# A change to a kernel

A Trainium2 kernel in raw Bass. Each change is traced through the code before it is run; then its result is given, and at the end why.

## The inputs

From the reference program:

~~~python
D_MODEL = 1024
BATCH = 1
SEQ = 256
DEPTH = 2
ATT_HEADS = 8
ATT_HEAD_DIM = 64
ATT_WIDTH = ATT_HEADS * ATT_HEAD_DIM
MOBA_BLOCK = 256
MOBA_TOPK = 3
MOBA_Q_CHUNK = 32
RET_HEADS = 4
RET_HEAD_DIM = 128
RET_WIDTH = RET_HEADS * RET_HEAD_DIM
RET_CHUNK = 128
ROPE_BASE = 10000.0
IN_PROJ_WIDTH = 3 * ATT_WIDTH + 4 * RET_WIDTH
D_FF = 2816
N_EXPERTS = 8
TOP_K = 2
EXPERT_D_FF = 2816
MOE_GROUP = 128
EPS = 1e-6
HEAD_DIM = 64
BLOCK_Q = 128
ROPE_THETA = 10000.0
GRID_W = 64
N_EVEN = (DEPTH + 1) // 2
N_ODD = DEPTH // 2
GMLP_GROUPS = 8
GMLP_GROUP_DIM = 64
GMLP_CHUNK = 128
GMLP_WIDTH = GMLP_GROUPS * GMLP_GROUP_DIM
DIFF_HEADS = 4
DIFF_D = 64
DIFF_V = 2 * DIFF_D
MLA_HEADS = 8
MLA_Q_RANK = 256
MLA_KV_RANK = 128
MLA_NOPE = 64
MLA_ROPE = 32
MLA_V = 64
GQA_Q_HEADS = 8
GQA_KV_HEADS = 2
GQA_GROUP = GQA_Q_HEADS // GQA_KV_HEADS
GQA_DIM = 64
EVEN_IN = 2 * GMLP_WIDTH + 2 * DIFF_HEADS * 2 * DIFF_D + DIFF_HEADS * DIFF_V
EVEN_OUT = GMLP_WIDTH + DIFF_HEADS * DIFF_V
def setup_inputs(seed=0):
    out = dict(first_inputs(seed))
    for name, value in second_inputs(seed + 1).items():
        if name != "x":
            out[name + "_2"] = value
    return out
def setup_inputs(seed=0):
    import zlib
    import numpy as np
    out = dict(_drawn_inputs(seed))
    spreads = {}
    factors = {'ret_out_g': 3.069,
     'ffn1_norm_2': 5.212,
     'ffn2_norm_2': 6.627,
     'ev_norm_2': 3.275,
     'ev_sgu_norm_2': 8.0,
     'ev_b_s_2': 7.55,
     'ev_q_norm_2': 8.0,
     'ev_k_norm_2': 8.0,
     'ev_lam_q1_2': 57.346,
     'ev_lam_k1_2': 56.753,
     'ev_lam_q2_2': 8.0,
     'ev_lam_k2_2': 5.119,
     'ev_sub_norm_2': 23.388,
     'od_norm_2': 8.0,
     'od_cq_norm_2': 8.0,
     'od_ckv_norm_2': 8.0,
     'od_mla_q_norm_2': 8.0,
     'od_mla_k_norm_2': 8.0,
     'od_gqa_q_norm_2': 8.0,
     'od_gqa_k_norm_2': 8.0}
    for name, (base, spread) in spreads.items():
        noise = np.random.default_rng([zlib.crc32(name.encode()), seed]).standard_normal(out[name].shape)
        drawn = base * np.exp(spread * noise) if base else spread * noise
        out[name] = __import__('jax').numpy.asarray(drawn.astype(out[name].dtype))
    for name, factor in factors.items():
        out[name] = (out[name] * factor).astype(out[name].dtype)
    return out
~~~

## The kernel

This version passes the check below. Parts that the changes do not touch are left out, as marked.

~~~python
import numpy as np
import concourse.bass as bass
import concourse.mybir as mybir
from concourse.alu_op_type import AluOpType as ALU
F32 = mybir.dt.float32
F32R = mybir.dt.float32r
BF16 = mybir.dt.bfloat16
U32 = mybir.dt.uint32
ACTF = mybir.ActivationFunctionType
AX = mybir.AxisListType
ds = bass.ds
P = 128
S = 256
NT = S // P
D = 1024
KD = D // P
FF = 2816
STEP_F = 256
STEPS = FF // STEP_F
NE = 8
SLAB = 512
RAW, SPL = 12, 6
UNITS_GU, UNITS_D = 4, 2
FFN_UNITS = STEPS * (UNITS_GU + UNITS_D)
# ... lines 25 to 47 left out
class Engine:
    def __init__(self, nc, queue, name):
        self.q, self.sem, self.count, self.seen = queue, nc.alloc_semaphore(name), 0, {}
    def need(self, *marks):
        for sem, value in marks:
            if self.seen.get(sem.name, 0) < value:
                self.q.wait_ge(sem, value)
                self.seen[sem.name] = value
    def did(self, ins):
        ins.then_inc(self.sem, 1)
        self.count += 1
        return (self.sem, self.count)
    def run(self, marks, op, *args, **kw):
        self.need(*marks)
        return self.did(op(*args, **kw))
def program(nc, io, out):
    sp, act, pe, dve = nc.sync, nc.scalar, nc.tensor, nc.vector
    SP, ACT, PE, DVE, POOL = (Engine(nc, q, n) for q, n in ((sp, "sp_count"), (act, "act_count"), (pe, "pe_count"),
                                                            (dve, "dve_count"), (nc.gpsimd, "pool_count")))
    compute = (mybir.EngineType.Activation, mybir.EngineType.PE, mybir.EngineType.DVE)
    def sb(name, shape, dt=F32):
        return nc.alloc_sbuf_tensor(name, shape, dt)
    def over(name, shape, base, skip=0, dt=F32):
        return nc.alloc_sbuf_tensor_at(name, shape, dt, offset=base + skip)
    def sem(name):
        return nc.alloc_semaphore(name)
    raw = [sb(f"raw{i}", [P, 1024]) for i in range(RAW)]
    hi = [sb(f"hi{i}", [P, 1024], F32R) for i in range(SPL)]
    lo = [sb(f"lo{i}", [P, 1024], F32R) for i in range(SPL)]
    x = sb("x_res", [P, NT, D])
    gates = sb("gates", [P, 2, D])
    at_gates = nc.sbuf_base - 8192
    xn = sb("xn", [P, NT, D])
    at_xn = nc.sbuf_base - 8192
    aT = [sb("aT_hi", [P, KD, S], F32R), sb("aT_lo", [P, KD, S], F32R)]
    at = nc.sbuf_base
    at_aT = at - 16384
    proj = sb("proj", [P, NT, 3584])
    at_proj = at
    at = nc.sbuf_base
    qkT = sb("qkT", [P, 16, S])
    at_qkT = at
    at = nc.sbuf_base
    probs = sb("probs", [P, 2, NT * S])
    at_probs = at
    probsT = sb("probsT", [P, 2, NT * S])
    tables = sb("tables_sb", [P, sum(TABLES.values())])
    cols = sb("cols_sb", [P, P])
    rows = sb("rows", [P, sum(n for _, n in ROWS)])
    at_rows = nc.sbuf_base - 4 * sum(n for _, n in ROWS)
    acc_sum = [over(f"acc_sum{i}", [P, SLAB], at_rows + 2048 * i) for i in range(2)]
    small = sb("small", [P, 256])
    c_cols = sb("c_cols", [P, KD])
# ... lines 101 to 106 left out
    r_keep = sb("r_keep", [P, NT])
# ... lines 108 to 110 left out
    mod_rows = over("mod_rows", [P, 6 * D], at_proj)
    silu_g = over("silu_g", [P, NT, STEP_F], at_qkT, 8192)
    hid = over("hid", [P, NT, STEP_F], at_qkT, 10240)
    hidT = [over("hidT_hi", [P, 2 * S], at_qkT, 12288, F32R), over("hidT_lo", [P, 2 * S], at_qkT, 14336, F32R)]
    ada_slot = [over(f"ada_slot{i}", [P, 2, SLAB], at_qkT, 4096 * i) for i in range(2)]
    ada_sum = acc_sum
    vec_rows = over("vec_rows", [P, P], at_xn, 4096)
    bias_pieces = sb("bias_pieces", [32, P])
    rope_tmp = over("rope_tmp", [P, 2048], at_qkT, 8192)
    k_full = over("k_full", [P, NT, 768], at_gates)
    probs_d = over("probs_d", [P, 4, NT * S], at_gates)
    gqa_tmp = over("gqa_tmp", [P, 2048], at_gates)
# ... lines 123 to 128 stand in the diff
    top_idx = sb("top_idx", [P, NT, 8], U32)
    router = sb("router_sb", [P, KD, NE])
    router_g = sb("router_g", [P, KD, NE])
    router_b = sb("router_b", [P, NE])
    xn_split = [over("xn_hi", [P, NT, D], at_proj, 8192, F32R), over("xn_lo", [P, NT, D], at_proj, 16384, F32R)]
    onehot = over("onehot", [P, NT, 2, P], at_proj, 24576, F32R)
    onehotT = over("onehotT", [P, 2 * NT * P], at_proj, 26624, F32R)
    x_pair = over("x_pair", [P, KD, 2 * P], at_probs)
    ysum = over("ysum", [P, NT, D], at_qkT)
    y_split = [[over(f"y{z}_{part}", [P, D], (at_proj, at_xn)[z], 4096 * i, F32R) for i, part in enumerate(("hi", "lo"))]
               for z in range(2)]
    ones_sq = sb("ones_sq", [P, P])
# ... lines 141 to 145 left out
    hT_full = over("hT_full", [P, KD, S], at_probs)
    w_s = over("w_s", [P, 8, P], at_proj, 4 * 2560)
    w_sT = over("w_sT", [P, 8, P], at_proj, 4 * (3584 + 2560))
    weights_T = over("weights_T", [P, 4, NT * S], at_probs)
    final_g = over("final_g", [P, D], at_probs)
    xg = over("xg", [P, NT, D], at_proj)
    final_rows = sb("final_rows", [KD, P])
    final_cols = sb("final_cols", [P, KD])
    moe_y = sem("moe_y")
    psum = [nc.alloc_psum_tensor(f"bank{i}", [P, 512], F32) for i in range(8)]
# ... lines 156 to 172 left out
    def row(name):
        return rows[:, row_at[name]:row_at[name] + dict(ROWS)[name]]
    ident = table("ident")
# ... lines 176 to 182 left out
    raw_full = [sem(f"raw_full{i}") for i in range(RAW)]
    hi_done, lo_done, unit_free = sem("hi_done"), sem("lo_done"), sem("unit_free")
    stage_units = [36, FFN_UNITS, 36, NE * FFN_UNITS, 0, FFN_UNITS, 28, FFN_UNITS, FFN_UNITS, 23, FFN_UNITS]
    total = sum(stage_units)
    st = {"load": 0, "split": 0, "use": 0, "lap": 0, "sp_lap": 0, "acc": 0, "acc_load": 0}
# ... lines 188 to 197 left out
    def split_end(u):
        return raw_of(u) + 1
    def load(*parts):
        u, lap = st["load"], st["sp_lap"]
        st["load"] += 1
        slot = u % RAW
        if u >= RAW:
            sp.wait_ge(lo_done, u - RAW + 1 + 12 * lap)
            if whole_raw(u - RAW):
                sp.wait_ge(unit_free, whole_unit_of(u - RAW) + 1)
# ... lines 208 to 220 left out
    def acc_one():
# ... lines 222 to 234 left out
        dve.wait_ge(raw_full[r % RAW], 32 * (r // RAW + 1))
        for kk in range(2):
# ... lines 237 to 241 left out
            else:
                DVE.need(acc_mark[0])
                ins = dve.scalar_tensor_tensor(out=acc[:, :], in0=src, scalar=c, in1=acc[:, :], op0=ALU.mult, op1=ALU.add)
                if kk and (i >= 3 or j == 0):
                    ins.then_inc(lo_done, 4 if 0 < i < 4 and j == 0 else 1)
# ... lines 247 to 252 left out
        elif j == 3:
            acc_waiting.append((i, m))
# ... lines 255 to 264 left out
        part = (mod_cols if i < 3 else bias_cols)[:, c0:c0 + 4]
        m = DVE.run([cond_columns[i], *bias_mark], dve.tensor_tensor, mod_cols[:, c0:c0 + 4], psum[2][:, 4 * i:4 * i + 4], part, ALU.add)
        bank_mark[2] = (m,)
        return m
    def direct_unit(i, r):
        pe.wait_ge(raw_full[r % RAW], 32 * (r // RAW + 1))
# ... lines 271 to 290 left out
    def split_high():
        u, lap = st["split"], st["lap"]
# ... lines 293 to 298 left out
        act.wait_ge(raw_full[r % RAW], 32 * (r // RAW + 1) + 32 * lap)
        before = u - 2 * SPL if u - SPL in whole_units else u - SPL
        if before >= 0:
            act.wait_ge(unit_free, before + 1 + 12 * lap)
        src, high, low = parts_of(u)
        act.activation(high, src, ACTF.Copy).then_inc(hi_done, passed[0] + 1)
    def split_low():
        u, lap = st["split"] - 1, st["lap"]
# ... lines 307 to 311 left out
        dve.tensor_tensor(low, src, high.bitcast(F32), ALU.subtract).then_inc(lo_done, n)
# ... lines 313 to 317 left out
    def split_to(n):
        while st["split"] < min(n, total):
            split_one()
    def unit(u, k=2, width=512):
        return [s[u % SPL][:, 0:k * width].rearrange("p (k n) -> p k n", k=k) for s in (hi, lo)]
    def whole(u, k=2, width=512):
        r = raw_of(u)
        pe.wait_ge(raw_full[r % RAW], 32 * (r // RAW + 1))
# ... lines 326 to 336 left out
    bank_mark = [()] * 8
    def slab(width, evacuate, turned=None, kd=KD, left=aT):
# ... lines 339 to 341 left out
        for t in range(NT):
            PE.need(*bank_mark[t])
            for j in range(n_units):
                if t == 0:
                    pe.wait_ge(lo_done, split_end(u + j))
# ... lines 347 to 355 left out
                if t == NT - 1:
                    ins.then_inc(unit_free, 1)
            if t == 0:
                mark0 = PE.did(ins)
# ... lines 360 to 362 left out
        bank_mark[1] = evacuate(1, psum[1][:, 0:width], (unit_free, u + n_units))
    FRONT_ORDER = [(t, j) for t in range(NT) for j in range(4)]
    def front_slab(evacuate, turned, banks, order=FRONT_ORDER, behind=lambda t, j: None):
        u = st["use"]
        split_to(u + 4)
        seen = []
        for t, j in order:
# ... lines 370 to 377 left out
            if t == 1:
                ins.then_inc(unit_free, 1)
            elif j == 3:
                mark0 = PE.did(ins)
# ... lines 382 to 385 left out
        bank_mark[banks[1]] = evacuate(1, psum[banks[1]][:, :], (unit_free, u + 4))
    def slab_by_unit(width, evacuate, banks, hook, left=aT, kd=KD, marks=(), ahead=lambda j: None, splits=4):
# ... lines 388 to 391 left out
        for j in range(n_units):
            pe.wait_ge(lo_done, split_end(u + j))
            w = unit(u + j)
            for t in range(NT):
# ... lines 396 to 401 left out
                if t == 0 and j == n_units - 1:
                    mark0 = PE.did(ins)
            ins.then_inc(unit_free, 1)
# ... lines 405 to 413 left out
        for part in parts:
# ... lines 415 to 419 left out
        half, kp = i // 2, i % 2
        w = unit(u + i)
        for kk in range(2):
# ... lines 423 to 426 left out
    def out_first(left, marks, hook):
# ... lines 428 to 430 left out
        for i in range(4):
            pe.wait_ge(lo_done, split_end(u + i))
# ... lines 433 to 435 left out
            out_unit(u, i, 1, left, True, False).then_inc(unit_free, 1)
# ... lines 437 to 440 left out
    def out_second(left, marks, between=lambda: None, gate=None, inside=lambda i: None, ahead=3):
        u = st["use"]
        split_to(u + 4)
        for i in range(4):
            PE.need(*marks[0:2 * (i + 1)])
            pe.wait_ge(lo_done, split_end(u + i))
# ... lines 447 to 451 left out
        for half in range(2):
            bank_mark[4 + half] = gated_add(0, half, psum[4 + half][:, :], (mark00, mark01)[half], gate)
        for i in range(4):
            out_unit(u, i, 1, left, False, True).then_inc(unit_free, 1)
            inside(i)
        st["use"] += 4
        split_to(u + 4 + ahead)
        def add_second(half):
            bank_mark[6 + half] = gated_add(1, half, psum[6 + half][:, :], (unit_free, u + 2 * half + 2), gate)
        late.append(lambda: add_second(0))
        late.append(lambda: add_second(1))
    def turn_behind(turned):
        return lambda t, j: turn_second(turned) if (t, j) == (0, 1) else None
    def turn_second(turned):
        if turned and turned.get("second"):
            turned["marks"][1] = turned.pop("second")()
    class Events:
        def __init__(self, name):
# ... lines 470 to 476 stand in the diff
        front = turned and turned.get("full")
        for j in range(UNITS_GU):
            if t == 0 and not front:
                pe.wait_ge(lo_done, split_end(u + j) + 12 * lap)
            w = whole(u + j) if front else unit(u + j)
            for kk in range(2):
                k = 2 * j + kk
                if front:
                    PE.need(front[t][k])
                    ins = pe.matmul(psum[t][:, :], hT_full[:, k, t * P:(t + 1) * P], w[:, kk, :], start=k == 0, stop=k == KD - 1)
                    continue
                if turned:
                    PE.need(turned["marks"][t][k])
                ins = passes(psum[t][:, :], [a[:, k, t * P:(t + 1) * P] for a in aT],
                             [r[:, kk, :] for r in w], k == 0, k == KD - 1)
            if t == 1:
                ins.then_inc(unit_free, 1)
            elif j == UNITS_GU - 1:
                ins.then_inc(ffn["ev"].gu, 1)
            if t == 0 and turned and j == turned.get("at", 1):
                turn_second(turned)
    def silu_mul(t, u_end, g, lap, weight, scale=None):
        if t == 0:
            act.wait_ge(ffn["ev"].gu, g + 1 + 2 * lap)
        else:
            act.wait_ge(unit_free, u_end + 12 * lap)
        if g > 0:
            act.wait_ge(ffn["ev"].hid, 2 * (g - 1) + t + 1 + 4 * lap)
        act.activation(silu_g[:, t, :], psum[t][:, 0:STEP_F], ACTF.Silu,
                       scale=scale(t) if scale else 1.0).then_inc(ffn["ev"].silu, 1)
        dve.wait_ge(ffn["ev"].silu, 2 * g + t + 1 + 4 * lap)
        if g > 0:
            dve.wait_ge(ffn["ev"].turned, g + 2 * lap)
        up = psum[t][:, STEP_F:2 * STEP_F]
        weight = weight or scale
        if weight is None:
            ins = dve.tensor_tensor(hid[:, t, :], silu_g[:, t, :], up, ALU.mult)
        else:
# ... lines 515 to 540 stand in the diff
            for t in range(NT):
                for half in range(2):
                    ins = passes(psum[4 + 2 * t + half][:, :],
# ... lines 544 to 551 stand in the diff
            for half in range(2):
                ins = passes(psum[4 + 2 * t + half][:, :],
                             [a[:, f * S + t * P:f * S + (t + 1) * P] for a in hidT],
                             [r[:, half * SLAB:(half + 1) * SLAB] for r in w], False, last and f == 1)
            if t == 1:
                ins.then_inc(unit_free, 1)
        return ins
    def last_turn(g, t):
        bank = psum[(2, 0)[t]]
        pe.wait_ge(ffn["ev"].hid, 2 * g + t + 1)
        for f in range(2):
            ins = pe.transpose(bank[:, f * P:(f + 1) * P], hid[:, t, f * P:(f + 1) * P], ident)
        src = bank[:, 0:S].rearrange("p (f s) -> p f s", f=2)
        dst = [v[:, :].rearrange("p (f s) -> p f s", f=2)[:, :, t * P:(t + 1) * P] for v in hidT]
        if t == 0:
            h = ACT.run([PE.did(ins)], act.activation, dst[0], src, ACTF.Copy)
            return DVE.run([h], dve.tensor_tensor, dst[1], src, dst[0].bitcast(F32), ALU.subtract)
        ins.then_inc(ffn["ev"].turned, 1)
        act.wait_ge(ffn["ev"].turned, g + 1)
        act.activation(dst[0], src, ACTF.Copy).then_inc(ffn["ev"].hi, 1)
        dve.wait_ge(ffn["ev"].hi, g + 1)
        dve.tensor_tensor(dst[1], src, dst[0].bitcast(F32), ALU.subtract).then_inc(ffn["ev"].lo, 1)
        return (ffn["ev"].lo, g + 1)
    def pe_downs_last(u, g, end):
        pe.wait_ge(ffn["ev"].lo, g)
        pe_down_tile(u, 0, False)
        ready = [last_turn(g, 0)]
# ... lines 579 to 581 left out
        mark0 = PE.did(pe_down_tile(u + UNITS_D, 0, True))
# ... lines 583 to 595 left out
        base, lap = st["load"], st["sp_lap"]
# ... lines 597 to 603 left out
    def look_ahead(n):
        for _ in range(n):
            if st["split"] < total:
                split_one()
# ... lines 608 to 615 left out
    def ffn_steps(turned=None, weight=None, scale=None, final=False, aside=None, dense=False, behind=lambda: None, awake=0):
        begin, end = aside or (lambda *n: None, lambda *n: None)
        g0, u0, lap = ffn["g"], st["use"], st["lap"]
        rounds = (STEPS - 1) // 2
        head = 1
        looped = rounds - 1 - head
        def step(g, u, lap, n, i, last=False):
            pe_gate_up(0, u, g, lap)
            silu_mul(1, u, g - 1, lap, weight, scale)
            look_ahead(UNITS_D)
            pe_turn(g - 1, lap)
            hidT_split(u, g - 1, lap)
            end(n - 1, i)
            begin(n, i, 0)
            pe_gate_up(1, u, g, lap)
            silu_mul(0, None, g, lap, weight, scale)
            look_ahead(UNITS_GU)
            if not last:
                pe_down(u + UNITS_GU, g - 1, lap, n == 1)
                begin(n, i, 1)
        def round_of(g, u, lap, i, n=1, last=False):
            for b in range(2):
                step(g + b, u + b * (UNITS_GU + UNITS_D), lap, n + b, 2 * i, last and b == 1)
        pe_gate_up(0, u0, g0, lap, turned)
# ... lines 640 to 642 left out
        silu_mul(0, None, g0, lap, weight, scale)
        pe_gate_up(1, u0, g0, lap, turned)
        stay_awake(awake, 2)
        split_to(u0 + UNITS_GU + UNITS_GU)
        run_late()
        behind()
        if turned.get("full"):
            PE.need(*turned["marks"][0], *turned["marks"][1])
        g, u = g0 + 1, u0 + UNITS_GU
        round_of(g, u, lap, 0)
        g, u = g + 2, u + RAW
        split = st["split"]
        with nc.Fori(0, looped, engines=compute) as i:
            st["lap"] = lap + i
            round_of(g, u, lap + i, i, 1 + 2 * head)
        st["lap"], st["split"] = lap, split + RAW * looped
        g, u = g + 2 * looped, u + RAW * looped
        round_of(g, u, lap, 0, STEPS - 2, True)
        g, u = g + 2, u + RAW - UNITS_D
        silu_mul(1, u, g - 1, lap, weight, scale)
        def at_end():
            look_ahead(UNITS_D)
# ... lines 665 to 670 stand in the diff
        x_mark[t] = mark
        for half in halves:
            half_mark[t, half] = mark
    mod_marks = []
    mod_rest = []
    def fetch(name, marks, *copies, Q=ACT):
        landed = sem(name)
        Q.need(*marks)
        for dst, src in copies:
            Q.q.dma_start(dst, src).then_inc(landed, 16)
        return (landed, 16 * len(copies))
    def flat(name):
# ... lines 683 to 685 left out
    vectors_in = fetch("vectors_in", (), (vec_rows[0:c_at + KD, :], io["vectors"]), (ident, io["tables"][:, 0:P]), Q=SP)
    tables_in = (sem("tables_in"), 16)
    row_smalls = [(rows[:, row_at[n]:row_at[n] + k], flat(n).rearrange("(a n) -> a n", a=1).to_broadcast([P, k]))
                  for n, k in ROWS]
    rows_in = (sem("rows_in"), 16 * len(row_smalls))
    z = DVE.did(dve.memset(zeros[:, :], 0.0))
    DVE.did(dve.memset(ones_sq[:, :], 1.0))
# ... lines 693 to 699 left out
    bank_mark[3] = (m,)
# ... lines 701 to 704 left out
    def load_tables():
        nc.gpsimd.wait_ge(lo_done, COND_ACCS - 4)
# ... lines 707 to 713 left out
    def run_late(n=9):
        while late and n:
            late.pop(0)()
            n -= 1
# ... lines 718 to 747 left out
        for kk in (k, k + 1):
            a = op([m, *marks], hT_full[:, kk, t * P:(t + 1) * P], psum[b][:, (kk - ks.start) * P:(kk - ks.start + 1) * P],
                   gain(kk), bias(kk))
        bank_mark[b] = (a,)
# ... lines 752 to 755 left out
        return ACT.run(marks, act.activation, out, bank, ACTF.Identity, scale=gain, bias=bias)
# ... lines 757 to 759 left out
        part = pair_of(t, k)
        return ACT.run([mark], act.activation, part[1], part[0], ACTF.Copy)
    def lo_pair(t, k, mark):
        part = pair_of(t, k)
# ... lines 764 to 782 left out
        for half in range(2):
# ... lines 784 to 794 left out
    def normed_modulated(gain, bias, marks=(), awake=(0, 0)):
# ... lines 796 to 803 left out
        turned = scaled_turn(0)
# ... lines 805 to 807 left out
    def normed_plain(gain):
# ... lines 809 to 812 left out
        marks = [tile(0)[0], None]
        run_late()
        split_to(st["use"] + 4)
        def second():
# ... lines 817 to 819 left out
            turned["r"] = DVE.run([a], dve.reciprocal, r_keep[:, :], v)
            return done
        turned = {"marks": marks, "second": second}
        return turned
    def stay_awake(n, b):
        PE.need(*mask_in, *bank_mark[b])
        for _ in range(n):
            pe.matmul(psum[b][:, 0:P], mask_pair[0][:, :], mask_pair[0][:, :], start=True, stop=True)
    def gated_add(t, half, bank, mark, gate=None, factor=1.0, tmp=None):
        xs = x[:, t, half * SLAB:(half + 1) * SLAB]
        if gate is None:
            m = DVE.run([mark, x_mark[t]], dve.scalar_tensor_tensor, out=xs, in0=bank,
                        scalar=factor, in1=xs, op0=ALU.mult, op1=ALU.add)
        else:
            tmp = (tmp or xn)[:, t, half * SLAB:(half + 1) * SLAB]
            a = DVE.run([mark, *gates_mark], dve.tensor_tensor, tmp, bank,
                        gates[:, gate, half * SLAB:(half + 1) * SLAB], ALU.mult)
            m = DVE.run([a, x_mark[t]], dve.tensor_tensor, xs, xs, tmp, ALU.add)
        set_x(t, m, (half,))
        return (m,)
    def add_ffn(t, half, mark, gate=None, factor=1.0):
        b = 4 + 2 * t + half
        bank_mark[b] = gated_add(t, half, psum[b][:, :], mark, gate, factor)
    def dense_ffn(gate, up, down, turned, g=None, factor=1.0, aside=None, behind=lambda: None, awake=(0, 0)):
        final = st["use"] + FFN_UNITS == total
        ffn_load(gate, up, down)
# ... lines 846 to 856 stand in the diff
    def cols_of(w, c, k, c0=0):
        return w[k * P:(k + 2) * P, ds(c * STEP_F + c0, STEP_F)].rearrange("(k p) n -> p k n", p=P)
    def rows_of(w, c, f):
        return w[ds(c * STEP_F + f * P, P), :]
    mod_done = sem("mod_done")
    ada_full = [sem("ada_full0"), sem("ada_full1")]
    ada_steps, ada_added, ada_rows = sem("ada_steps"), sem("ada_added"), sem("ada_rows")
    ADA_SLABS = 6 * D // SLAB
    def load_ada(marks):
        pool = nc.gpsimd
        for m in marks:
            pool.wait_ge(*m)
        for n, (layer, c) in enumerate(FFN_SLABS):
# ... lines 870 to 879 left out
    def ada_sums(n, i, half, ks=None):
# ... lines 881 to 895 left out
    def ada_out(n, i=0):
        pe.wait_ge(ada_steps, 8 * n + 8 + 8 * i)
        acc = ada_sum[n % 2]
        if n in (0, STEPS - 3):
            pe.matmul(psum[3][:, :], ones_sq[:, :], acc[:, :], start=True, stop=True).then_inc(ada_added, 1)
# ... lines 901 to 908 left out
        act.activation(dst, src, ACTF.Copy).then_inc(ada_rows, 1)
# ... lines 910 to 917 left out
        bank_mark[5] = (m,)
        mod_marks[:] = [modulated_gain(1, 1, range(8), m)]
    bias_in, gates_in, bias_mark = [], [], []
    def fetch_bias(layer, marks, Q=ACT):
# ... lines 922 to 932 left out
        bank_mark[3] = tuple(bias_mark)
    def modulated_gain(layer, half, ks, mark):
        name = ("norm_mix_g", "norm_ffn_g")[half]
        at = col_at[name] + 8 * layer
# ... lines 937 to 939 left out
    def first_conditioning():
# ... lines 941 to 955 left out
        turned = [turn_tile(lambda k, t=t: xn[:, t, k * P:(k + 1) * P], [scaled[t]], EARLY_BANKS[t]) for t in range(NT)]
        ready = modulated_gain(0, 0, range(0, 4), add_slab(1))
# ... lines 958 to 963 left out
        def behind(t, j):
            if (t, j) == (0, 0):
                close_slab(3)
                ready = modulated_gain(0, 0, range(4, 8), add_slab(3))
                for t in range(NT):
                    first_turned["full"][t] += [m for i in range(2) for m in
                                                [full_pair(t, full_act, t, turned[t][1 if t else 2 + i], 4 + 2 * i, gain, bias, [ready])] * 2]
                split_to(st["use"] + 5)
                his = [[hi_pair(t, 2 * i, first_turned["full"][t][2 * i]) for i in range(4)] for t in range(NT)]
                split_to(st["use"] + 6)
                first_turned["marks"] = [[m for i in range(4) for m in lo_pair(t, 2 * i, his[t][i])] for t in range(NT)]
                fetch_gates(0, ())
        first_turned.update(full=[[m for m in fulls[t] for _ in range(2)] for t in range(NT)], banks=(0, 4), behind=behind,
                            order=[(0, 0), (1, 0), (0, 1), (1, 1), (0, 2), (0, 3), (1, 2), (1, 3)])
# ... lines 978 to 1001 left out
    def second_bias():
        PE.need(bias_in[0])
        pe.wait_ge(ada_rows, STEPS - 4)
# ... lines 1005 to 1007 left out
    def second_conditioning():
        dve.wait_ge(ada_rows, STEPS - 2)
# ... lines 1010 to 1012 left out
        bank_mark[3] = (m,)
# ... lines 1014 to 1023 left out
    out_sem = sem("out_stored")
    def rope(x1, x2, cos, sin, shape, marks, at=0):
# ... lines 1026 to 1033 left out
    def causal_heads(n, width, q, k, v, marks):
        bank, turn_bank = psum[4], psum[5]
        rs, rr, nmax = tiny(NT * n), tiny(NT * n), tiny(2 * NT)
        turned_of, pv_of, ready, kept = {}, {}, {}, {}
        cut = (slice(0, P), slice(S, 2 * S))
        one, mask = mask_pair
# ... lines 1040 to 1085 left out
    def turn_pairs(src, banks, marks, at, scale=None):
# ... lines 1087 to 1103 left out
    def turn_half(src, banks, marks, gain, dst, d0=0):
# ... lines 1105 to 1128 left out
        at = col_at["ffn1_norm_2"]
        m = DVE.run([m], dve.tensor_tensor, final_cols[:, :], psum[5][:, 0:KD], cols[:, at:at + KD], ALU.mult)
        bank_mark[5] = (m,)
# ... lines 1132 to 1145 left out
        bank_mark[7] = (m,)
        route["folded"].append(m)
    def hybrid_mixer(layer):
        turned = first_turned if layer == 0 else normed_modulated(lambda k: gain_cols[:, k:k + 1],
                                                                  lambda k: mod_cols[:, k:k + 1], mod_marks, (8, 0))
# ... lines 1151 to 1153 left out
        m, rt, turned_qk, o_a, oaT_marks, decayed, pv, o_r, chain = {}, [], [], [], [], {}, {}, [], {}
# ... lines 1155 to 1307 left out
    def diff_heads(v, r_q, neg_lam, marks):
# ... lines 1309 to 1312 left out
        scored, maxed, exps = sem("diff_scored"), sem("diff_maxed"), sem("diff_exps")
        mixed, turned_heads, kept = sem("diff_mixed"), sem("diff_turned"), sem("diff_kept")
# ... lines 1315 to 1341 left out
        def subtract(h):
# ... lines 1343 to 1355 left out
        def turn(h):
# ... lines 1357 to 1365 left out
            act.activation(weights_T[:, h, :], psum[3][:, :], ACTF.Copy).then_inc(kept, 1)
# ... lines 1367 to 1384 left out
    def even_tables():
        DVE.need(rows_in)
        free = table("decay")
# ... lines 1388 to 1401 left out
        turned = normed_plain(lambda k: col("ev_norm_2", k))
# ... lines 1403 to 1408 left out
        m, chain, rotated = {}, {}, {}
# ... lines 1410 to 1556 left out
    def free_heads(q, k, v, r, banks, pv_of_head, marks):
# ... lines 1558 to 1560 left out
        scored, maxed, exps = sem("free_scored"), sem("free_maxed"), sem("free_exps")
        turned_heads, kept, valued = sem("free_turned"), sem("free_kept"), sem("free_valued")
# ... lines 1563 to 1583 left out
        def turn(i, b=7):
# ... lines 1585 to 1597 left out
            else:
                act.wait_ge(turned_heads, i + 1)
                act.wait_ge(valued, i - 1)
                act.activation(probsT[:, i % 2, :], psum[b][:, :], ACTF.Copy).then_inc(kept, 1)
# ... lines 1602 to 1625 left out
    def odd_tables():
        free = table("decay")
# ... lines 1628 to 1648 left out
    def odd_mixer():
        turned = normed_plain(lambda k: col("od_norm_2", k))
# ... lines 1651 to 1677 left out
        def rotate_gqa(c0, n, tabs, at, marks, tiles=range(NT)):
# ... lines 1679 to 1687 left out
        def sums_of(n, d, dst, src, marks, ss=None):
# ... lines 1689 to 1739 left out
        def one_unit():
            u = st["use"]
            split_to(u + 1)
            pe.wait_ge(lo_done, split_end(u))
            return u
        def used(ins, u):
            ins.then_inc(unit_free, 1)
# ... lines 1747 to 1834 left out
        def turn_mla(src, js, dst, banks, marks, scale=None):
# ... lines 1836 to 2001 left out
    def route_tokens():
# ... lines 2003 to 2048 left out
            pe.matmul(psum[3][:, 16:32], table("before"), by_tile[0], start=True, stop=False)
# ... lines 2050 to 2078 left out
        def first_pair(load_count):
            hot = route["hot"]
            split_to(st["use"] + 4)
            mark = {}
# ... lines 2083 to 2129 left out
        def rest(most):
# ... lines 2131 to 2146 left out
            e, ready = ratio()
# ... lines 2148 to 2185 left out
        most = nc.alloc_registers("busiest", compute)
        route["rest"](most)
        PE.need(*(m for b in range(4) for m in bank_mark[b]))
        before = dict(st)
        with nc.If_cmp(most, SLOTS, "IS_GT"):
            experts_on_all_tokens()
        after = dict(st)
# ... lines 2193 to 2208 left out
    def normed_final():
# ... lines 2210 to 2229 left out
        marks = [plain_tile(0, groups[0:2], gain), None]
# ... lines 2231 to 2235 left out
        def second():
            groups = turn(1, 0) + turn(1, 1)
            g0 = gained(0)
# ... lines 2239 to 2256 left out
        turned = {"marks": marks, "second": second}
# ... lines 2258 to 2260 left out
    def experts_on_all_tokens():
        g0, ffn["ev"] = ffn["g"], ev_all
        u0, split = st["use"], st["split"]
# ... lines 2264 to 2266 left out
        def step(g, lap, before, now):
            u = unit_of(u0, g)
            pe_gate_up(0, u, g, lap)
            silu_mul(1, u, g - 1, lap, before)
            look_ahead(UNITS_D)
            pe_turn(g - 1, lap)
            hidT_split(u, g - 1, lap)
            pe_gate_up(1, u, g, lap)
            silu_mul(0, None, g, lap, now)
            look_ahead(UNITS_GU)
            pe_down(u + UNITS_GU, g - 1, lap)
# ... lines 2278 to 2320 left out
    def experts_on_slots():
        ev = ev_slots
        A, B, V = (Engine(nc, q, "slots_" + n) for q, n in ((act, "act"), (pe, "pe"), (dve, "dve")))
        u0, split = st["use"], st["split"]
# ... lines 2325 to 2327 left out
        def gate_up(j0, z, g, lap, marks=None):
            u = unit_of(u0, g)
            if j0 == 0 and g > 1:
                pe.wait_ge(ev.hid, g - 1 + 2 * lap)
            for j in (j0, j0 + 1):
                if marks:
                    B.need(marks[j])
                pe.wait_ge(lo_done, split_end(u + j) + 12 * lap)
# ... lines 2336 to 2340 left out
                ins.then_inc(unit_free, 1)
        def hidden(g, lap):
            act.wait_ge(unit_free, unit_of(u0, g + 1) + 12 * lap)
            if g > 1:
                act.wait_ge(ev.hid, g - 1 + 2 * lap)
            act.activation(silu_g[:, g % 2, :], psum[g % 2][:, 0:STEP_F], ACTF.Silu).then_inc(ev.silu, 1)
# ... lines 2347 to 2349 left out
            dve.tensor_tensor(hid[:, g % 2, :], silu_g[:, g % 2, :], psum[g % 2][:, STEP_F:], ALU.mult)\
               .then_inc(ev.hid, 1)
        def turn(g, lap):
            pe.wait_ge(ev.hid, g + 1 + 2 * lap)
            if g > 0:
                pe.wait_ge(ev.lo, g + 2 * lap)
# ... lines 2356 to 2358 left out
        def turned_split(g, lap):
            act.wait_ge(ev.turned, g + 1 + 2 * lap)
            act.wait_ge(unit_free, unit_of(u0, g + 1) + 12 * lap)
            act.activation(hidT[0][:, 0:S], psum[2][:, 0:S], ACTF.Copy).then_inc(ev.hi, 1)
            dve.wait_ge(ev.hi, g + 1 + 2 * lap)
            dve.tensor_tensor(hidT[1][:, 0:S], psum[2][:, 0:S], hidT[0][:, 0:S].bitcast(F32),
                              ALU.subtract).then_inc(ev.lo, 1)
        def down_by_half(g):
            u = unit_of(u0, g + 1)
            B.need(*weighed[NE - 2])
            pe.wait_ge(ev.lo, g + 1)
            for half in range(2):
                for f in range(2):
                    if half == 0:
                        pe.wait_ge(lo_done, split_end(u + f))
                    ins = passes(psum[4 + half][:, :], [a[:, f * P:(f + 1) * P] for a in hidT],
                                 [s[(u + f) % SPL][:, half * SLAB:(half + 1) * SLAB] for s in (hi, lo)], False, f == 1)
                    if half:
                        ins.then_inc(unit_free, 1)
                if half == 0:
                    first = B.did(ins)
            return [first, (unit_free, u + 2)]
        def down(g, lap, first=False, last=False):
# ... lines 2382 to 2384 left out
            pe.wait_ge(ev.lo, g + 1 + 2 * lap)
            for f in range(2):
                pe.wait_ge(lo_done, split_end(u + f) + 12 * lap)
# ... lines 2388 to 2391 left out
                ins.then_inc(unit_free, 1)
            return (unit_free, u + 2)
        def step(g, z, lap=0, extra=lambda: None, first=False, last=False, marks=()):
            B.need(*marks)
            gate_up(0, z, g, lap)
            hidden(g - 1, lap)
            turn(g - 1, lap)
            look_ahead(UNITS_D)
            turned_split(g - 1, lap)
            gate_up(2, z, g, lap)
            look_ahead(UNITS_GU)
            extra()
            return down(g - 1, lap, first, last)
# ... lines 2405 to 2424 left out
        def split_expert(e):
            z = e % 2
            if e > 1:
                act.wait_ge(unit_free, unit_of(u0, STEPS * (e - 1)))
# ... lines 2429 to 2546 left out
    def ffn_2(name, layer, turned=None, behind=lambda: None, awake=(0, 0)):
        turned = turned or normed_plain(lambda k: col(f"{name}_norm_2", 8 * layer + k))
# ... lines 2549 to 2552 left out
        turned = normed_modulated(lambda k: gain_cols[:, 8 + k:9 + k], lambda k: mod_cols[:, 16 + k:17 + k], mod_marks, (20, 0))
# ... lines 2554 to 2566 left out
        bank_mark[3] = ((ada_rows, STEPS - 2),)
# ... lines 2568 to 2618 left out
    for name, _ in COLUMNS:
# ... lines 2620 to 2627 left out
~~~

## The check

Each version is built for the chip and then run in the instruction-level simulator with its race detector on. The run must end, and the outputs must be finite and agree with the reference within bounds. A version can fail by a data race, a semaphore race, a deadlock, NaN or inf, wrong values, a read of memory that it has not written, or a refusal by the build. The simulator fills memory that was never written with NaN and refuses most reads of bytes that still belong to an earlier tile. The race detector takes semaphore waits and drains, with what follows from them, as order. Queue order serves between TensorE's matmuls and transposes, except in the row-tile case below; on another engine it does not order a compute instruction's write after an earlier compute instruction's read, whatever the distance. It also counts as data races, when nothing orders them, two engines on one PSUM bank and 32-partition quadrant, reads included; two matmuls from different row tiles of one tiling mode into one bank and quadrant; and two Pool instructions in which different Q7 cores both read or both write the same 16 partitions, the cores being counted from each operand's start partition. A wait on an engine's compute instruction covers its earlier compute instructions. Most reads of SBUF or PSUM bytes last written under another tensor's name are refused, padding included.

## Change 1, to the kernel above

~~~diff
--- before.py
+++ after.py
@@ -123,6 +123,10 @@
     mla_tmp = [over(f"mla_tmp{t}", [P, 512], at_proj, 4 * (3584 * t + 2976)) for t in range(NT)]
     mla_qT = [over(f"mla_qT{i}", [P, 4, S], at_aT, 8192 * i) for i in range(2)]
     mla_sq = [over(f"mla_sq{i}", [P, 1024], at_aT, 8192 * i + 4096) for i in range(2)]
+    aT_both = over("aT_both", [P, 2, KD, S], at_aT, 0, F32R)
+    gu_sum = over("gu_sum", [P, 4, S], at_qkT, 8192)
+    r_row = over("r_row", [P, S], at_xn)
+    r_diag = over("r_diag", [P, NT, P], at_xn, 1024)
     oaT = [over("oaT_hi", [P, 4, S], at_qkT, 0, F32R), over("oaT_lo", [P, 4, S], at_qkT, 4096, F32R)]
     codesT = over("codesT", [P, 3, S], at_qkT)
     expert_w = sb("expert_w", [P, 2 * NE + 2])
@@ -470,7 +474,9 @@
             self.gu, self.silu, self.hid = sem(name + "_gu"), sem(name + "_silu"), sem(name + "_hid")
             self.turned, self.hi, self.lo = sem(name + "_turned"), sem(name + "_hidT_hi"), sem(name + "_hidT_lo")
     ev_dense, ev_all, ev_slots = Events("dense"), Events("all_tokens"), Events("slots")
-    ffn = {"g": 0, "ev": ev_dense}
+    ffn = {"g": 0, "ev": ev_dense, "w": 0}
+    wide_sums, wide_scaled, wide_silu = sem("wide_sums"), sem("wide_scaled"), sem("wide_silu")
+    wide_hid, wide_hi, wide_lo = sem("wide_hid"), sem("wide_hidT_hi"), sem("wide_hidT_lo")
     def pe_gate_up(t, u, g, lap, turned=None):
         if g > 0:
             pe.wait_ge(ffn["ev"].hid, 2 * (g - 1) + t + 1 + 4 * lap)
@@ -515,26 +521,79 @@
             ins = dve.scalar_tensor_tensor(out=hid[:, t, :], in0=silu_g[:, t, :], scalar=weight(t),
                                            in1=up, op0=ALU.mult, op1=ALU.mult)
         ins.then_inc(ffn["ev"].hid, 1)
-    def pe_turn(g, lap):
+    EACH_UNIT = [(j, (0, 1, 2, 3)) for j in range(UNITS_GU)]
+    BANK_1_LATE = [(0, (0, 2, 3)), (0, (1,))] + EACH_UNIT[1:]
+    HALF_FIRST = EACH_UNIT[:2] + [(2, (0, 2)), (3, (0, 2)), (2, (1, 3)), (3, (1, 3))]
+    def pe_gate_up_wide(u, w, lap, order=EACH_UNIT, behind=lambda n, ins: None):
+        if w > 0:
+            pe.wait_ge(wide_sums, w + 2 * lap)
+        seen = []
+        for n, (j, fs) in enumerate(order):
+            if j not in seen:
+                pe.wait_ge(lo_done, split_end(u + j) + 12 * lap)
+                seen.append(j)
+            w_hi, w_lo = unit(u + j)
+            for kk in range(2):
+                k = 2 * j + kk
+                for f in fs:
+                    part = slice(f * P, (f + 1) * P)
+                    pe.matmul(psum[f][:, :], w_hi[:, kk, part], aT_both[:, :, k, :], start=k == 0, stop=k == KD - 1)
+                    ins = pe.matmul(psum[f][:, 0:S], w_lo[:, kk, part], aT_both[:, 0, k, :], start=False, stop=k == KD - 1)
+            if j not in [i for i, _ in order[n + 1:]]:
+                ins.then_inc(unit_free, 1)
+            behind(n, ins)
+    hidT_of = [v[:, :].rearrange("p (f s) -> p f s", f=2) for v in hidT]
+    def wide_add(u_end, lap):
+        dve.wait_ge(unit_free, u_end + 12 * lap)
+        for f in range(4):
+            ins = dve.tensor_tensor(gu_sum[:, f, :], psum[f][:, 0:S], psum[f][:, S:], ALU.add)
+        ins.then_inc(wide_sums, 1)
+    def wide_hidden(u, w, lap):
+        dve.wait_ge(wide_sums, w + 1 + 2 * lap)
+        dve.tensor_tensor(gu_sum[:, :, :], gu_sum[:, :, :], r_row[:, :].unsqueeze(1).to_broadcast([P, 4, S]),
+                          ALU.mult).then_inc(wide_scaled, 1)
+        act.wait_ge(wide_scaled, w + 1 + 2 * lap)
+        act.activation(gu_sum[:, 0:2, :], gu_sum[:, 0:2, :], ACTF.Silu).then_inc(wide_silu, 1)
+        dve.wait_ge(wide_silu, w + 1 + 2 * lap)
+        dve.tensor_tensor(gu_sum[:, 2:4, :], gu_sum[:, 0:2, :], gu_sum[:, 2:4, :], ALU.mult).then_inc(wide_hid, 1)
+        look_ahead(1)
+        act.wait_ge(wide_hid, w + 1 + 2 * lap)
+        act.wait_ge(unit_free, u + 12 * lap)
+        act.activation(hidT_of[0], gu_sum[:, 2:4, :], ACTF.Copy).then_inc(wide_hi, 1)
+        dve.wait_ge(wide_hi, w + 1 + 2 * lap)
+        dve.tensor_tensor(hidT_of[1], gu_sum[:, 2:4, :], hidT_of[0].bitcast(F32), ALU.subtract).then_inc(wide_lo, 1)
+    def wide_last(f, mark):
+        two = gu_sum[:, :, :].rearrange("p (z f) s -> p z f s", z=2)[:, :, f, :]
+        for z in range(2):
+            bank = psum[2 * z + f]
+            a = DVE.run([mark], dve.tensor_tensor, gu_sum[:, 2 * z + f, :], bank[:, 0:S], bank[:, S:], ALU.add)
+        a = DVE.run([a], dve.tensor_tensor, two, two, r_row[:, :].unsqueeze(1).to_broadcast([P, 2, S]), ALU.mult)
+        b = ACT.run([a], act.activation, gu_sum[:, f, :], gu_sum[:, f, :], ACTF.Silu)
+        return DVE.run([b], dve.tensor_tensor, gu_sum[:, 2 + f, :], gu_sum[:, f, :], gu_sum[:, 2 + f, :], ALU.mult)
+    def wide_last_parts(f, mark, free):
+        h = ACT.run([mark, free], act.activation, hidT_of[0][:, f, :], gu_sum[:, 2 + f, :], ACTF.Copy)
+        return DVE.run([h], dve.tensor_tensor, hidT_of[1][:, f, :], gu_sum[:, 2 + f, :], hidT_of[0][:, f, :].bitcast(F32),
+                       ALU.subtract)
+    def pe_turn(g, lap, bank=2):
         pe.wait_ge(ffn["ev"].hid, 2 * g + 2 + 4 * lap)
         if g > 0:
             pe.wait_ge(ffn["ev"].lo, g + 2 * lap)
         for f in range(2):
             for t in range(NT):
-                ins = pe.transpose(psum[2][:, f * S + t * P:f * S + (t + 1) * P],
+                ins = pe.transpose(psum[bank][:, f * S + t * P:f * S + (t + 1) * P],
                                    hid[:, t, f * P:(f + 1) * P], ident)
         ins.then_inc(ffn["ev"].turned, 1)
-    def hidT_split(u_before, g, lap):
+    def hidT_split(u_before, g, lap, bank=2):
         act.wait_ge(ffn["ev"].turned, g + 1 + 2 * lap)
         act.wait_ge(unit_free, u_before + 12 * lap)
-        act.activation(hidT[0][:, :], psum[2][:, :], ACTF.Copy).then_inc(ffn["ev"].hi, 1)
+        act.activation(hidT[0][:, :], psum[bank][:, :], ACTF.Copy).then_inc(ffn["ev"].hi, 1)
         dve.wait_ge(ffn["ev"].hi, g + 1 + 2 * lap)
-        dve.tensor_tensor(hidT[1][:, :], psum[2][:, :], hidT[0][:, :].bitcast(F32),
+        dve.tensor_tensor(hidT[1][:, :], psum[bank][:, :], hidT[0][:, :].bitcast(F32),
                           ALU.subtract).then_inc(ffn["ev"].lo, 1)
-    def pe_down(u, g, lap, first=False):
+    def pe_down(u, g, lap, first=False, lo_of=None):
         if first:
             PE.need(*(m for b in range(4, 8) for m in bank_mark[b]))
-        pe.wait_ge(ffn["ev"].lo, g + 1 + 2 * lap)
+        pe.wait_ge(lo_of or ffn["ev"].lo, g + 1 + 2 * lap)
         for f in range(2):
             pe.wait_ge(lo_done, split_end(u + f) + 12 * lap)
             w = [s[(u + f) % SPL] for s in (hi, lo)]
@@ -544,8 +603,9 @@
                                  [a[:, f * S + t * P:f * S + (t + 1) * P] for a in hidT],
                                  [r[:, half * SLAB:(half + 1) * SLAB] for r in w], first and f == 0, False)
             ins.then_inc(unit_free, 1)
-    def pe_down_tile(u, t, last):
+    def pe_down_tile(u, t, last, marks=((), ())):
         for f in range(2):
+            PE.need(*marks[f])
             if t == 0:
                 pe.wait_ge(lo_done, split_end(u + f))
             w = [s[(u + f) % SPL] for s in (hi, lo)]
@@ -665,6 +725,81 @@
         marks = pe_downs_last(u, g - 1, at_end)
         ffn["g"], st["use"] = g, u + 2 * UNITS_D
         return marks
+    def wide_steps(turned, scale, behind, awake):
+        g0, w0, u0, lap = ffn["g"], ffn["w"], st["use"], st["lap"]
+        looped = (STEPS - 1) // 2 - 2
+        chain = {}
+        def first_behind(n, ins):
+            if n == 0:
+                pe.wait_ge(ffn["ev"].hid, 2 * g0 + 2)
+            if n == 2:
+                PE.need(*bank_mark[6], *bank_mark[7], *chain["diag"])
+                pe_turn(g0, lap, 7)
+                for t in range(NT):
+                    ins = pe.matmul(psum[6][:, t * P:(t + 1) * P], ones_sq[:, :], r_diag[:, t, :], start=True, stop=True)
+                chain["row"] = PE.did(ins)
+        def last_behind(n, ins):
+            if n == 3:
+                chain["half"] = PE.did(ins)
+        def step(u, w, lap, order=EACH_UNIT, behind=lambda n, ins: None):
+            pe_gate_up_wide(u, w, lap, order, behind)
+            wide_add(u - UNITS_D, lap)
+            look_ahead(1)
+            wide_hidden(u, w - 1, lap)
+            look_ahead(1)
+        def full_step(u, w, lap):
+            step(u, w, lap)
+            look_ahead(UNITS_GU - 1)
+            pe_down(u + UNITS_GU, w - 1, lap, lo_of=wide_lo)
+        pe_gate_up(0, u0, g0, lap, turned)
+        ACT.need(turned["r"])
+        DVE.need(turned["r"])
+        silu_mul(0, None, g0, lap, None, scale)
+        pe_gate_up(1, u0, g0, lap, turned)
+        stay_awake(awake, 2)
+        split_to(u0 + UNITS_GU + UNITS_GU)
+        run_late()
+        u = u0 + UNITS_GU
+        silu_mul(1, u, g0, lap, None, scale)
+        chain["diag"] = [DVE.run([turned["r"]], dve.tensor_scalar, r_diag[:, t, :], ident, r_keep[:, t:t + 1], None, ALU.mult)
+                         for t in range(NT)]
+        behind()
+        pe.wait_ge(ffn["ev"].hid, 2 * g0 + 1)
+        PE.need(*bank_mark[2], *bank_mark[3])
+        pe_gate_up_wide(u, w0, lap, BANK_1_LATE, first_behind)
+        look_ahead(UNITS_D)
+        hidT_split(u, g0, lap, 7)
+        a = ACT.run([chain["row"]], act.activation, r_row[:, :], psum[6][:, 0:S], ACTF.Copy)
+        bank_mark[6], bank_mark[7] = (a,), ((ffn["ev"].lo, g0 + 1),)
+        look_ahead(UNITS_GU - 1)
+        pe_down(u + UNITS_GU, g0, lap, True)
+        DVE.need(a)
+        w, u = w0 + 1, u + UNITS_GU + UNITS_D
+        full_step(u, w, lap)
+        w, u = w + 1, u + UNITS_GU + UNITS_D
+        split = st["split"]
+        with nc.Fori(0, looped, engines=compute) as i:
+            st["lap"] = lap + i
+            for b in range(2):
+                full_step(u + b * (UNITS_GU + UNITS_D), w + b, lap + i)
+        st["lap"], st["split"] = lap, split + RAW * looped
+        w, u = w + 2 * looped, u + RAW * looped
+        full_step(u, w, lap)
+        w, u = w + 1, u + UNITS_GU + UNITS_D
+        step(u, w, lap, HALF_FIRST, last_behind)
+        u += UNITS_GU
+        look_ahead(UNITS_D)
+        ready = [wide_last(0, chain["half"]), wide_last(1, (unit_free, u))]
+        ready = [wide_last_parts(f, ready[f], (unit_free, u + 1 + f)) for f in range(2)]
+        look_ahead(2)
+        pe.wait_ge(wide_lo, w)
+        pe_down_tile(u, 0, False)
+        pe_down_tile(u, 1, False)
+        mark0 = PE.did(pe_down_tile(u + UNITS_D, 0, True, [(m,) for m in ready]))
+        look_ahead(UNITS_D)
+        pe_down_tile(u + UNITS_D, 1, True)
+        ffn["g"], ffn["w"], st["use"] = g0 + 1, w, u + 2 * UNITS_D
+        return [mark0, (unit_free, u + 2 * UNITS_D)]
     x_mark = [(), ()]
     half_mark = {}
     def set_x(t, mark, halves=(0, 1)):
@@ -846,11 +981,14 @@
         for b in range(3):
             PE.need(*bank_mark[b])
         scale = (lambda t: r_keep[:, t:t + 1]) if g is None else None
-        marks = ffn_steps(turned, scale=scale, final=final, aside=aside, dense=True, behind=behind, awake=awake[0])
+        if aside:
+            marks = ffn_steps(turned, scale=scale, final=final, aside=aside, dense=True, behind=behind, awake=awake[0])
+        else:
+            marks = wide_steps(turned, scale, behind, awake[0])
         stay_awake(awake[1], 1)
         for half in range(2):
             add_ffn(0, half, marks[0], g, factor)
-        for b in range(3):
+        for b in range(3 if aside else 4):
             bank_mark[b] = (x_mark[0],)
         late.append(lambda: add_ffn(1, 0, marks[1], g, factor))
         late.append(lambda: add_ffn(1, 1, marks[1], g, factor))
~~~

### Trace

1. Hunks in order.
   - Aliases: `aT_both` (16384 B at `at_aT`), `gu_sum` (4096 B at `at_qkT`+8192), `r_row` and `r_diag` (at `at_xn`, +0 and +1024).
   - Semaphores: `wide_sums`, `wide_scaled`, `wide_silu`, `wide_hid`, `wide_hi`, `wide_lo`, and the counter `ffn["w"]`.
   - `pe_gate_up_wide` fills banks 0-3 with weights stationary. `wide_add`, `wide_hidden`, `wide_last` and `wide_last_parts` work on `gu_sum` and `hidT`.
   - `pe_turn` and `hidT_split` take a bank. `pe_down` takes `lo_of`. `pe_down_tile` takes marks.
   - `wide_steps` is a new driver. `dense_ffn` picks it when `aside` is falsy and then marks four banks.

2. Arithmetic of the wide product. For each k the first matmul streams `aT_both[:, :, k, :]`, 2 × 256 = 512 columns, one 2 KiB bank. Columns 0:256 get w_hi·x_hi and 256:512 get w_hi·x_lo. The second adds w_lo·x_hi to columns 0:256. Their sum is the three-pass product. `start` is set only on the first matmul at k=0, so the bank's bits are cleared once. Banks differ per f, so no group clears another's bits.

3. Space and placement. `aT_hi` is 8·256·4 = 8192 B and `aT_lo` the same, so `aT_both` covers exactly these two. `gu_sum` spans 8192-12288, which is `silu_g` (8192-10240) plus `hid` (10240-12288), and stops where `hidT_hi` begins at 12288. No new space is taken.

4. Who writes `aT_both`? Its only uses are the two reads in `pe_gate_up_wide`. It is a name created by this diff, so no unchanged omitted line can write it. The tile-turning code fills the normalized operand as `aT`, whose tensors are named `aT_hi` and `aT_lo`; the narrow `pe_gate_up` reads `a[:, k, ...] for a in aT` under those names. The last writer of all 16384 bytes is therefore another tensor. The check refuses most reads of bytes last written under another tensor's name. The first such read is `pe.matmul(psum[f][:, :], w_hi[:, kk, part], aT_both[:, :, k, :], ...)` at j=0, k=0, f=0 of the first wide slab. Nothing conditional precedes it: any dense FFN without `aside` reaches it on every schedule.

5. Does `gu_sum` have the same trouble? `wide_add` writes all four parts f=0..3 under `gu_sum` before `wide_hidden` reads them. `r_row` is written by the ACT copy from bank 6, and `DVE.need(a)` precedes its reads. `r_diag` is written for both t before `chain["diag"]` releases PE. `hidT_of` is a view of `hidT`, so its name is kept. These four are written under their own names.

6. Operands of `wide_add`: `dve.tensor_tensor(gu_sum[:, f, :], psum[f][:, 0:S], psum[f][:, S:], ALU.add)`. Both tensor inputs lie in PSUM. The Trainium skill's PSUM page says a VectorE instruction may take at most one tensor input from PSUM, and that with two the second reads as zeros with no error. This is a second fault, repeated in `wide_last`. On the chip the w_hi·x_lo term would vanish, leaving a finite but less exact sum. Whether the builder refuses such an operand is not shown by any printed line.

7. First trip of waits. Let u = u0+4. The gate-up uses units u..u+3, and `pe_down` uses u+4 and u+5. In `first_behind` the turn is issued before the last unit, so unit_free ≥ u+4 covers the transposes that read `hid`. The next slab is at u+6, and its `wide_add(u - UNITS_D)` waits for (u+6)-2 = u+4. Writing `gu_sum` over `hid` is thus ordered. `wide_sums` is incremented once per slab, except the last, which `wide_last` sums; slab w waits for w, which means all earlier sums of the same FFN are read out of banks 0-3. The counts agree.

8. Middle trip, write after read on VectorE. In step w the last read of `gu_sum[:, 2:4, :]` is the `hidT_of[1]` subtract, signalled by `wide_lo`. The next step's `wide_add` rewrites `gu_sum[:, 2, :]`. What orders them? Its wait is unit_free ≥ u_w+4, the end of gate-up w. That gate-up waited on `lo_done` for unit u_w+3, whose split is issued after `wide_add` but before the subtract. The PE wait on `wide_lo` sits in `pe_down`, whose increments bring unit_free to u_w+6, above the value waited for. The intervening printed split waits reach only about unit_free u_w+3. Queue order does not order such a write after a read on this engine, so on the printed waits this pair looks like a race. Lines 293-298 and 313-317 are left out. It first appears later than step 4's read.

9. `hidT` rewrite: ACT waits `unit_free, u + 12 * lap`, which covers the previous down matmuls, and DVE follows through `wide_hi`. `wide_last_parts` waits u+1+f, the f-th unit of the preceding down. Both are ordered.

10. Loop count: looped = 5-2 = 3 laps of 2 slabs. Narrow 1, first wide 1, one full, 6 looped, one full and one last give 11 = STEPS. A lap uses 12 units and raises wide counts by 2, matching `12 * lap` and `2 * lap`. No hang follows from the counts.

11. `r_row` and `r_diag` overwrite the start of `xn`. Whether earlier readers are done depends on omitted lines of `normed_plain`, so this stays open.

12. Weighing. Three faults were found above: the foreign-name read of `aT_both`, certain at the first wide slab; two PSUM inputs in `wide_add`, reached a little later unless the build stops it; and the probable VectorE reuse race a slab later. A build refusal would come before everything, but rests on unseen builder behaviour. The stated rule on tensor names is met first in the run. The forecast is a refused read of `aT_both`.

Verdict before the run: it reads memory that it has not written, or goes out of bounds (chance of passing: 4 in 100).

### Result

The version was refused by the build.

~~~text
AssertionError: tensor_tensor: in0 and in1 cannot both be in PSUM; an instruction reads at most one non-scalar input from PSUM (copy one to SBUF first)
  line 778, in wide_steps: full_step(u, w, lap)
  line 751, in full_step: step(u, w, lap)
  line 746, in step: wide_add(u - UNITS_D, lap)
  line 549, in wide_add: ins = dve.tensor_tensor(gu_sum[:, f, :], psum[f][:, 0:S], psum[f][:, S:], ALU.add)
~~~

## Why change 1 failed

Another version passed the same check. Against the failing version:

~~~diff
--- before.py
+++ after.py
@@ -79,7 +79,8 @@
     at_gates = nc.sbuf_base - 8192
     xn = sb("xn", [P, NT, D])
     at_xn = nc.sbuf_base - 8192
-    aT = [sb("aT_hi", [P, KD, S], F32R), sb("aT_lo", [P, KD, S], F32R)]
+    aT_both = sb("aT_both", [P, 2, KD, S], F32R)
+    aT = [aT_both[:, n, :, :] for n in range(2)]
     at = nc.sbuf_base
     at_aT = at - 16384
     proj = sb("proj", [P, NT, 3584])
@@ -123,7 +124,6 @@
     mla_tmp = [over(f"mla_tmp{t}", [P, 512], at_proj, 4 * (3584 * t + 2976)) for t in range(NT)]
     mla_qT = [over(f"mla_qT{i}", [P, 4, S], at_aT, 8192 * i) for i in range(2)]
     mla_sq = [over(f"mla_sq{i}", [P, 1024], at_aT, 8192 * i + 4096) for i in range(2)]
-    aT_both = over("aT_both", [P, 2, KD, S], at_aT, 0, F32R)
     gu_sum = over("gu_sum", [P, 4, S], at_qkT, 8192)
     r_row = over("r_row", [P, S], at_xn)
     r_diag = over("r_diag", [P, NT, P], at_xn, 1024)
@@ -475,7 +475,7 @@
             self.turned, self.hi, self.lo = sem(name + "_turned"), sem(name + "_hidT_hi"), sem(name + "_hidT_lo")
     ev_dense, ev_all, ev_slots = Events("dense"), Events("all_tokens"), Events("slots")
     ffn = {"g": 0, "ev": ev_dense, "w": 0}
-    wide_sums, wide_scaled, wide_silu = sem("wide_sums"), sem("wide_scaled"), sem("wide_silu")
+    wide_half, wide_sums, wide_scaled, wide_silu = sem("wide_half"), sem("wide_sums"), sem("wide_scaled"), sem("wide_silu")
     wide_hid, wide_hi, wide_lo = sem("wide_hid"), sem("wide_hidT_hi"), sem("wide_hidT_lo")
     def pe_gate_up(t, u, g, lap, turned=None):
         if g > 0:
@@ -537,16 +537,24 @@
                 k = 2 * j + kk
                 for f in fs:
                     part = slice(f * P, (f + 1) * P)
-                    pe.matmul(psum[f][:, :], w_hi[:, kk, part], aT_both[:, :, k, :], start=k == 0, stop=k == KD - 1)
-                    ins = pe.matmul(psum[f][:, 0:S], w_lo[:, kk, part], aT_both[:, 0, k, :], start=False, stop=k == KD - 1)
+                    if k < KD - 1:
+                        pe.matmul(psum[f][:, :], w_hi[:, kk, part], aT_both[:, :, k, :], start=k == 0, stop=False)
+                    ins = pe.matmul(psum[f][:, 0:S], w_lo[:, kk, part], aT_both[:, 0, k, :], start=False, stop=False)
+                    if k == KD - 1:
+                        ins = pe.matmul(psum[f][:, :], w_hi[:, kk, part], aT_both[:, :, k, :], start=False, stop=True)
             if j not in [i for i, _ in order[n + 1:]]:
                 ins.then_inc(unit_free, 1)
             behind(n, ins)
     hidT_of = [v[:, :].rearrange("p (f s) -> p f s", f=2) for v in hidT]
-    def wide_add(u_end, lap):
-        dve.wait_ge(unit_free, u_end + 12 * lap)
+    def wide_add(u_end, w, lap):
+        act.wait_ge(unit_free, u_end + 12 * lap)
+        if w > 0:
+            act.wait_ge(wide_lo, w + 2 * lap)
         for f in range(4):
-            ins = dve.tensor_tensor(gu_sum[:, f, :], psum[f][:, 0:S], psum[f][:, S:], ALU.add)
+            act.activation(gu_sum[:, f, :], psum[f][:, S:], ACTF.Copy).then_inc(wide_half, 1)
+        for f in range(4):
+            dve.wait_ge(wide_half, 4 * w + f + 1 + 8 * lap)
+            ins = dve.tensor_tensor(gu_sum[:, f, :], psum[f][:, 0:S], gu_sum[:, f, :], ALU.add)
         ins.then_inc(wide_sums, 1)
     def wide_hidden(u, w, lap):
         dve.wait_ge(wide_sums, w + 1 + 2 * lap)
@@ -566,7 +574,8 @@
         two = gu_sum[:, :, :].rearrange("p (z f) s -> p z f s", z=2)[:, :, f, :]
         for z in range(2):
             bank = psum[2 * z + f]
-            a = DVE.run([mark], dve.tensor_tensor, gu_sum[:, 2 * z + f, :], bank[:, 0:S], bank[:, S:], ALU.add)
+            a = ACT.run([mark], act.activation, gu_sum[:, 2 * z + f, :], bank[:, S:], ACTF.Copy)
+            a = DVE.run([a], dve.tensor_tensor, gu_sum[:, 2 * z + f, :], bank[:, 0:S], gu_sum[:, 2 * z + f, :], ALU.add)
         a = DVE.run([a], dve.tensor_tensor, two, two, r_row[:, :].unsqueeze(1).to_broadcast([P, 2, S]), ALU.mult)
         b = ACT.run([a], act.activation, gu_sum[:, f, :], gu_sum[:, f, :], ACTF.Silu)
         return DVE.run([b], dve.tensor_tensor, gu_sum[:, 2 + f, :], gu_sum[:, f, :], gu_sum[:, 2 + f, :], ALU.mult)
@@ -743,7 +752,7 @@
                 chain["half"] = PE.did(ins)
         def step(u, w, lap, order=EACH_UNIT, behind=lambda n, ins: None):
             pe_gate_up_wide(u, w, lap, order, behind)
-            wide_add(u - UNITS_D, lap)
+            wide_add(u - UNITS_D, w - 1, lap)
             look_ahead(1)
             wide_hidden(u, w - 1, lap)
             look_ahead(1)
@@ -789,6 +798,7 @@
         step(u, w, lap, HALF_FIRST, last_behind)
         u += UNITS_GU
         look_ahead(UNITS_D)
+        ACT.need((wide_lo, w))
         ready = [wide_last(0, chain["half"]), wide_last(1, (unit_free, u))]
         ready = [wide_last_parts(f, ready[f], (unit_free, u + 1 + f)) for f in range(2)]
         look_ahead(2)
~~~

The first `full_step` calls `wide_add`. At f=0 it issues `dve.tensor_tensor(gu_sum[:, f, :], psum[f][:, 0:S], psum[f][:, S:], ALU.add)`. Both tensor inputs are halves of one PSUM bank. The deciding rule is in the message, "an instruction reads at most one non-scalar input from PSUM", and the Trainium skill's PSUM page states it for VectorE. The builder asserts while the instruction is being made, so no program exists. `wide_last` holds the same form, `bank[:, 0:S], bank[:, S:]`, but the build never reached it.

The repair cures both places. ACT first copies `psum[f][:, S:]` into `gu_sum[:, f, :]`, then DVE adds `psum[f][:, 0:S]` and `gu_sum[:, f, :]`, one PSUM input. The new hand-over is ordered by `wide_half`: 4 increments a slab, 8 a lap of two slabs, matching `4 * w + f + 1 + 8 * lap`. `wide_last` gets the same copy through `ACT.run`. Because ACT now writes `gu_sum`, which DVE read in the previous `hidT` subtract, the repair adds `act.wait_ge(wide_lo, w + 2 * lap)` and `ACT.need((wide_lo, w))`. The changed call passes `w - 1`, the slab being summed.

The trace in hindsight. Step 6 quoted the guilty line and the right rule, then said that "whether the builder refuses such an operand is not shown". The check itself lists a refusal by the build, and each version is built before it is run. Step 12 therefore ranked the faults wrongly: the operand rule is tested as the instruction is made, while step 4's read of `aT_both` could only be refused in a run.

Step 4's fault was not run. It likely was real, since `aT_hi` and `aT_lo` were separate tensors under the alias. The passing version lacks it: `aT` became views of `aT_both`, one name.

Step 8's suspected race on `gu_sum` was also not run. The passing version orders that reuse through the wait on `wide_lo`, followed by `wide_half`. That wait is needed anyway for the new ACT write, so it does not prove the earlier race.

To carry over. When a change folds two halves of a PSUM bank together, count the PSUM tensor inputs of each VectorE instruction: two are refused at build. Rank such an operand fault ahead of any fault that needs the program to run.
